# A change to a kernel

A Trainium2 kernel in Tile for eight cores. Each change is traced through the code before it is run; then its result is given, and at the end why.

## The inputs

From the reference program:

~~~python
D_MODEL = 1024
BATCH = 1
SEQ = 512
DEPTH = 1
CHUNK = 64
MIX_WIDTH = D_MODEL
A_HEADS = 8
A_KV_HEADS = 2
A_HEAD_DIM = 64
A_WIDTH = A_HEADS * A_HEAD_DIM
WINDOW = 128
WINDOW_CHUNKS = max(1, round(WINDOW / CHUNK))
B_HEADS = 4
B_KEY_DIM = 128
B_VAL_DIM = 128
B_WIDTH = B_HEADS * B_VAL_DIM
ROPE_BASE = 10000.0
GN_EPS = 1e-5
REL_BUCKETS = 32
REL_MAX_DIST = 128
N_GROUPS = 4
EXPERTS_PER_GROUP = 4
N_EXPERTS = N_GROUPS * EXPERTS_PER_GROUP
TOP_K_IN_GROUP = 2
D_EXPERT = 512
RMS_EPS = 1e-6
IN_SPLITS = [A_WIDTH, A_KV_HEADS * A_HEAD_DIM, A_KV_HEADS * A_HEAD_DIM,
             B_HEADS * B_KEY_DIM, B_HEADS * B_KEY_DIM, B_WIDTH, B_WIDTH]
IN_COLS = sum(IN_SPLITS)
kernel_name = "hymba_swa_sink_retention_hier_moe"
_drawn_inputs = setup_float32
def setup_float32(seed: int = 0) -> dict:
    key = jax.random.key(0)
    ks = jax.random.split(key, 17)
    f = jnp.float32
    nrm = lambda k, shape, s: jax.random.normal(k, shape, f) * s
    return {
        "x": nrm(ks[0], (BATCH, SEQ, D_MODEL), 1.0),
        "norm1_g": 1.0 + nrm(ks[1], (DEPTH, D_MODEL), 0.01),
        "w_in": nrm(ks[2], (DEPTH, D_MODEL, IN_COLS), D_MODEL ** -0.5),
        "attn_sinks": nrm(ks[3], (DEPTH, A_HEADS), 0.5),
        "rel_bias": nrm(ks[4], (REL_BUCKETS, A_HEADS), 0.5),
        "ret_gn_g": 1.0 + nrm(ks[5], (DEPTH, B_WIDTH), 0.01),
        "w_out": nrm(ks[6], (DEPTH, MIX_WIDTH, D_MODEL), MIX_WIDTH ** -0.5),
        "norm2_g": 1.0 + nrm(ks[7], (DEPTH, D_MODEL), 0.01),
        "router_group_w": nrm(ks[8], (DEPTH, D_MODEL, N_GROUPS), D_MODEL ** -0.5),
        "router_group_b": nrm(ks[9], (DEPTH, N_GROUPS), 0.01),
        "router_expert_w": nrm(ks[10], (DEPTH, D_MODEL, N_EXPERTS), D_MODEL ** -0.5),
        "router_expert_b": nrm(ks[11], (DEPTH, N_EXPERTS), 0.01),
        "w_gate": nrm(ks[12], (DEPTH, N_EXPERTS, D_MODEL, D_EXPERT), D_MODEL ** -0.5),
        "w_up": nrm(ks[13], (DEPTH, N_EXPERTS, D_MODEL, D_EXPERT), D_MODEL ** -0.5),
        "w_down": nrm(ks[14], (DEPTH, N_EXPERTS, D_EXPERT, D_MODEL), D_EXPERT ** -0.5),
        "final_norm_g": 1.0 + nrm(ks[15], (D_MODEL,), 0.01),
    }
def setup_float32(seed=0):
    import zlib
    import numpy as np
    out = dict(_drawn_inputs(seed))
    spreads = {}
    factors = {'norm1_g': 3.044,
     'attn_sinks': 64.0,
     'ret_gn_g': 5.344,
     'norm2_g': 4.455,
     'router_group_b': 36.768,
     'router_expert_b': 16.765,
     'final_norm_g': 32.846}
    for name, (base, spread) in spreads.items():
        noise = np.random.default_rng([zlib.crc32(name.encode()), seed]).standard_normal(out[name].shape)
        drawn = base * np.exp(spread * noise) if base else spread * noise
        out[name] = __import__('jax').numpy.asarray(drawn.astype(out[name].dtype))
    for name, factor in factors.items():
        out[name] = (out[name] * factor).astype(out[name].dtype)
    return out
def setup_inputs():
    return {k: jnp.asarray(v).astype(jnp.bfloat16) for k, v in setup_float32(0).items()}
~~~

## The kernel

This version passes the check below. Lines that stand in the diff are not repeated here, as marked.

~~~python
import math
import numpy as np
from concourse import mybir
import concourse.bass as bass
F32 = mybir.dt.float32
BF = mybir.dt.bfloat16
I32 = mybir.dt.int32
ALU = mybir.AluOpType
# ... lines 9 to 14 stand in the diff
        "w_gate": (None, CORES, None, None),
        "w_up": (None, CORES, None, None),
        "w_down": (None, CORES, None, None),
    }
def _bucket(rel):
    n = np.abs(rel)
    large = 8 + (
        np.log(np.maximum(n, 1).astype(np.float32) / np.float32(8))
        / np.float32(math.log(16))
        * np.float32(8)
    ).astype(np.int32)
    large = np.minimum(large, 15)
    return np.where(rel > 0, 16, 0) + np.where(n < 8, n, large)
def _tables():
    import ml_dtypes
    bf = ml_dtypes.bfloat16
    t = {}
    inv = (10000.0 ** (-np.arange(64, dtype=np.float32) / np.float32(64))).astype(np.float32)
    ang = (np.arange(512, dtype=np.float32)[:, None] * inv[None]).astype(np.float32)
    cos, sin = np.cos(ang.astype(np.float64)), np.sin(ang.astype(np.float64))
    rot = np.concatenate([cos, -sin, sin], axis=1).astype(np.float32)
    t["rot"] = np.ascontiguousarray(rot.reshape(4, 128, 192).transpose(1, 0, 2))
    m = np.arange(128)[:, None]
    n = np.arange(512)[None, :]
    dec = np.zeros((4, 128, 512), np.float64)
    for h in range(4):
        g = 1.0 - 2.0 ** (-5.0 - h)
        ok = (m // 64) <= (n // 64)
        dec[h] = np.where(ok, g ** np.abs(n - m), 0.0) * 128.0**-0.5
    t["dec"] = dec.astype(np.float32)
    rel = np.arange(-191, 128)
    t["onehot"] = (np.arange(32)[:, None] == _bucket(rel)[None, :]).astype(bf)
    q = np.arange(128)[:, None]
    col = np.arange(192)[None, :]
    jw = col - 64 * (q // 64)
    t["amask"] = np.where((jw >= 0) & (jw < 128), 0.0, -1e30).astype(np.float32)
    p = np.arange(128)
    c32 = np.zeros((128, 256), np.float32)
# ... lines 53 to 60 stand in the diff
    for a in range(4):
        for b in range(16):
            cb[np.arange(8) * 16 + b, 512 + a * 64 + a * 16 + b] = 1.0
    t["cb"] = cb.astype(bf)
    return t
def kernel(tc, ins, outs):
    nc = tc.nc
    pid = nc.partition_id()
    T = {k: nc.inline_tensor(v, name="tab_" + k) for k, v in _tables().items()}
    scr = nc.dram_tensor("bias_scratch", [128 * 319], F32, kind="Internal")
    x = ins["x"][0]
    w_in = ins["w_in"][0]
    out = outs[0][0]
    V, S, P, PE = nc.vector, nc.scalar, nc.gpsimd, nc.tensor
    from contextlib import ExitStack
# ... lines 76 to 94 stand in the diff
            (512 + 64 * (pid // 4), 320, 64),
# ... lines 96 to 121 stand in the diff
        g2b = T1([128, 8], BF, "g2b")
        P.dma_start(out=g2b[:], in_=ins["norm2_g"][0].rearrange("(k p) -> p k", p=128))
        rwb = T1([128, 8, 20], BF, "rwb")
        P.dma_start(out=rwb[:, :, 0:4], in_=ins["router_group_w"][0].rearrange("(k p) e -> p k e", p=128))
        P.dma_start(out=rwb[:, :, 4:20], in_=ins["router_expert_w"][0].rearrange("(k p) e -> p k e", p=128))
        rbb = T1([64, 20], BF, "rbb")
        P.dma_start(out=rbb[:, 0:4], in_=ins["router_group_b"][0:1, :].partition_broadcast(64))
# ... lines 129 to 137 stand in the diff
        for e in range(2):
# ... lines 139 to 157 stand in the diff
        P.tensor_tensor(rw[:], rwb[:], g2[:].unsqueeze(2).to_broadcast([128, 8, 20]), ALU.mult)
        rbias = T1([64, 20], F32, "rbias")
# ... lines 160 to 299 stand in the diff
        mh = T1([128, 4, 128], BF, "mh")
# ... lines 301 to 318 stand in the diff
        lg_ps = ps.tile([64, 20], F32, name="lgps", tag="a")
        for d in range(8):
# ... lines 321 to 335 stand in the diff
        S.activation(eg[:], lg[:, 0:4], ACT.Exp, bias=rt[:, 3:4], accum_out=rt[:, 4:5])
        pen = T1([64, 4], F32, "pen")
        V.tensor_scalar(pen[:], lg[:, 0:4], rt[:, 2:3], -1e30, ALU.is_lt, ALU.mult)
        em = T1([64, 16], F32, "em")
        V.tensor_tensor(
            em[:].rearrange("p (g e) -> p g e", g=4), lg[:, 4:20].rearrange("p (g e) -> p g e", g=4),
            pen[:].unsqueeze(2).to_broadcast([64, 4, 4]), ALU.add,
        )
        v8 = T1([64, 8], F32, "v8")
        V.max(v8[:], em[:])
# ... lines 346 to 362 stand in the diff
        V.tensor_scalar(mk[:], cw[:], 0.0, None, ALU.is_gt)
        pos_ps = ps.tile([128, 4, 2], F32, name="posps", tag="a")
        PE.matmul(pos_ps[:], lhsT=cb[:, 128:256], rhs=mk[:], start=True, stop=False)
        for s in range(3):
            n = 3 - s
            PE.matmul(
                pos_ps[:, s + 1 : 4, :], lhsT=cb[:, 256:384], rhs=mk[:, s : s + 1, :].to_broadcast([128, n, 2]), start=False, stop=s == 2
            )
        cnt_ps = ps.tile([128, 2], F32, name="cntps", tag="a")
        for s in range(4):
            PE.matmul(cnt_ps[:], lhsT=cb[:, 256:384], rhs=mk[:, s, :], start=s == 0, stop=s == 3)
        pm = T1([128, 4, 2], F32, "pm")
        V.tensor_scalar(pm[:], mk[:], -4096.0, 4096.0, ALU.mult, ALU.add)
        V.tensor_tensor(pm[:], pm[:], pos_ps[:], ALU.add)
# ... lines 377 to 429 stand in the diff
                            yp[:, h, :], lhsT=ac[:, f, :], rhs=wd[:, e, f, 512 * h : 512 * h + 512], start=f == 0, stop=f == 3
                        )
# ... lines 432 to 478 stand in the diff
~~~

## The check

Each version is built for the chip and then run in the instruction-level simulator with its race detector on. The run must end, and the outputs must be finite and agree with the reference within bounds. A version can fail by a data race, a semaphore race, a deadlock, NaN or inf, wrong values, a read of memory that it has not written, or a refusal by the build. The simulator fills memory that was never written with NaN and refuses most reads of bytes that still belong to an earlier tile. Tile gives a tile its slot at its first write; tiles of one tag take their slots in the order in which the code first writes them, while other ready work may be reordered; a deadlock over slots is found when the kernel is built. The race detector takes semaphore waits and drains, with what follows from them, as order. Queue order serves between TensorE's matmuls and transposes, except in the row-tile case below; on another engine it does not order a compute instruction's write after an earlier compute instruction's read, whatever the distance. It also counts as data races, when nothing orders them, two engines on one PSUM bank and 32-partition quadrant, reads included; two matmuls from different row tiles of one tiling mode into one bank and quadrant; and two Pool instructions in which different Q7 cores both read or both write the same 16 partitions, the cores being counted from each operand's start partition. A wait on an engine's compute instruction covers its earlier compute instructions. Most reads of SBUF or PSUM bytes last written under another tensor's name are refused, padding included.

## Change 1, to the kernel above

~~~diff
--- before.py
+++ after.py
@@ -9,6 +9,7 @@
 ACT = mybir.ActivationFunctionType
 AX = mybir.AxisListType
 CORES = ("core_a", "core_b", "hbm")
+CAP = 96
 G8 = [list(range(8))]
 def input_shard_spec():
     return {
@@ -53,8 +54,8 @@
     c32[:, 0:128] = np.eye(128)
     c32[:, 128:256] = ((p[:, None] % 16 == p[None, :] % 16) & (p[:, None] // 32 == p[None, :] // 32)) / 128.0
     t["c32"] = c32
+    t["ident"] = np.eye(128).astype(bf)
     cb = np.zeros((128, 4 * 128 + 256), np.float32)
-    cb[:, 0:128] = np.eye(128)
     cb[:, 128:256] = p[:, None] < p[None, :]
     cb[:, 256:384] = 1.0
     cb[:, 384:512] = p[None, :]
@@ -76,19 +77,20 @@
     with ExitStack() as es:
         cp = es.enter_context(tc.sbuf_pool(name="cp", bufs=1))
         wp = es.enter_context(tc.sbuf_pool(name="wp", bufs=2))
-        ps = es.enter_context(tc.psum_pool(name="ps", bufs=4))
-        pb = es.enter_context(tc.psum_pool(name="pb", bufs=2))
         def T1(shape, dt, name, tag=None):
             return cp.tile(shape, dt, name=name, tag=tag or name)
+        idb = T1([128, 128], BF, "idb")
         xt = T1([128, 4, 1024], BF, "xt", "s0")
-        for t in range(4):
-            nc.sync.dma_start(out=xt[:, t, :], in_=x[128 * t : 128 * t + 128, :])
-        cb = T1([128, 768], BF, "cb")
-        nc.scalar.dma_start(out=cb[:], in_=T["cb"][:, :])
         g1b = T1([128, 8], BF, "g1b")
+        nc.sync.dma_start(out=xt[:, 0, :], in_=x[0:128, :])
+        nc.sync.dma_start(out=xt[:, 1, :], in_=x[128:256, :])
+        nc.scalar.dma_start(out=idb[:], in_=T["ident"][:, :])
         nc.scalar.dma_start(out=g1b[:], in_=ins["norm1_g"][0].rearrange("(k p) -> p k", p=128))
+        nc.sync.dma_start(out=xt[:, 2, :], in_=x[256:384, :])
+        nc.sync.dma_start(out=xt[:, 3, :], in_=x[384:512, :])
         win = T1([128, 8, 576], BF, "win", "s3")
-        segs = [
+        wv = w_in.rearrange("(k p) c -> p k c", p=128)
+        for src, dst, n in (
             (768 + 128 * (pid // 2), 0, 128),
             (1280 + 128 * (pid // 2), 128, 128),
             (64 * pid, 256, 64),
@@ -96,26 +98,27 @@
             (640 + 64 * (pid // 4), 384, 64),
             (1792 + 64 * pid, 448, 64),
             (2304 + 64 * pid, 512, 64),
-        ]
-        wv = w_in.rearrange("(k p) c -> p k c", p=128)
-        for src, dst, n in segs:
+        ):
             nc.sync.dma_start(out=win[:, :, dst : dst + n], in_=wv[:, :, bass.ds(src, n)])
-        c32 = T1([128, 256], F32, "c32")
-        P.dma_start(out=c32[:], in_=T["c32"][:, :])
         oh = T1([32, 319], BF, "oh")
         P.dma_start(out=oh[:], in_=T["onehot"][:, :])
         rb = T1([32, 1], BF, "rb")
         P.dma_start(out=rb[:], in_=ins["rel_bias"][:, bass.ds(pid, 1)])
+        c32 = T1([128, 256], F32, "c32")
+        nc.sync.dma_start(out=c32[:], in_=T["c32"][:, :])
         rot = T1([128, 4, 192], F32, "rot")
-        P.dma_start(out=rot[:], in_=T["rot"][:, :, :])
-        amask = T1([128, 192], F32, "amask")
-        P.dma_start(out=amask[:], in_=T["amask"][:, :])
+        nc.sync.dma_start(out=rot[:], in_=T["rot"][:, :, :])
         sinkb = T1([128, 1], BF, "sinkb")
         P.dma_start(out=sinkb[:], in_=ins["attn_sinks"][0:1, bass.ds(pid, 1)].partition_broadcast(128))
         gnb = T1([128, 64], BF, "gnb")
         P.dma_start(out=gnb[:], in_=ins["ret_gn_g"][0:1, bass.ds(64 * pid, 64)].partition_broadcast(128))
+        amask = T1([128, 192], F32, "amask")
+        P.dma_start(out=amask[:], in_=T["amask"][:, :])
         dec = T1([128, 512], F32, "dec")
-        P.dma_start(out=dec[:], in_=T["dec"][bass.ds(pid // 2, 1)].rearrange("o m n -> (o m) n"))
+        nc.sync.dma_start(out=dec[:], in_=T["dec"][bass.ds(pid // 2, 1)].rearrange("o m n -> (o m) n"))
+        wo = T1([128, 8, 1024], BF, "wo")
+        nc.sync.dma_start(out=wo[0:64], in_=ins["w_out"][0, 0:512, :].rearrange("(r p) d -> p r d", p=64))
+        nc.sync.dma_start(out=wo[64:128], in_=ins["w_out"][0, 512:1024, :].rearrange("(r p) d -> p r d", p=64))
         xo = T1([64, 1024], BF, "xo")
         for a in range(4):
             P.dma_start(out=xo[16 * a : 16 * a + 16, :], in_=x[bass.ds(128 * a + 16 * pid, 16), :])
@@ -129,9 +132,8 @@
         P.dma_start(out=rbb[:, 4:20], in_=ins["router_expert_b"][0:1, :].partition_broadcast(64))
         gfb = T1([64, 1024], BF, "gfb")
         P.dma_start(out=gfb[:], in_=ins["final_norm_g"].rearrange("(o d) -> o d", o=1).partition_broadcast(64))
-        wo = T1([128, 8, 1024], BF, "wo")
-        nc.sync.dma_start(out=wo[0:64], in_=ins["w_out"][0, 0:512, :].rearrange("(r p) d -> p r d", p=64))
-        nc.sync.dma_start(out=wo[64:128], in_=ins["w_out"][0, 512:1024, :].rearrange("(r p) d -> p r d", p=64))
+        cb = T1([128, 768], BF, "cb")
+        P.dma_start(out=cb[:], in_=T["cb"][:, :])
         wg = T1([128, 2, 8, 512], BF, "wg")
         wu = T1([128, 2, 8, 512], BF, "wu")
         wd = T1([128, 2, 4, 1024], BF, "wd")
@@ -139,19 +141,150 @@
             nc.sync.dma_start(out=wg[:, e], in_=ins["w_gate"][0, e].rearrange("(k p) f -> p k f", p=128))
             nc.sync.dma_start(out=wu[:, e], in_=ins["w_up"][0, e].rearrange("(k p) f -> p k f", p=128))
             nc.sync.dma_start(out=wd[:, e], in_=ins["w_down"][0, e].rearrange("(k p) f -> p k f", p=128))
-        identb = cb[:, 0:128]
+        identb = idb[:]
         ident = c32[:, 0:128]
         mhalf = T1([128, 4], F32, "mhalf")
         V.memset(mhalf[:], -0.5)
         def rsqrt(o, i, eps):
             V.tensor_scalar(o, i, eps, None, ALU.add)
             P.tensor_tensor(o, o, mhalf[0 : o.shape[0], 0 : o.shape[1]], ALU.pow)
+        fp_ctx = tc.psum_pool(name="fp", bufs=6)
+        fp = fp_ctx.__enter__()
+        pj_ctx = tc.psum_pool(name="pjp", bufs=2)
+        pjp = pj_ctx.__enter__()
+        def PS(shape, name, dt=F32):
+            return fp.tile(shape, dt, name=name, tag="a")
         g1 = T1([128, 8], F32, "g1")
         V.tensor_scalar(g1[:], g1b[:], 32.0, None, ALU.mult)
+        xh = T1([128, 8, 512], BF, "xh", "s1")
+        xl = T1([128, 8, 512], BF, "xl", "s2")
+        ssq = T1([128, 4], F32, "ssq")
+        rs1 = T1([128, 4], F32, "rs1")
+        for t in range(2):
+            junk = wp.tile([128, 1024], BF, name="junk")
+            S.activation(junk[:], xt[:, t, :], ACT.Square, accum_out=ssq[:, t : t + 1])
+        for k in range(8):
+            tp = PS([128, 512], "tp", BF)
+            for t in range(4):
+                PE.transpose(tp[:, 128 * t : 128 * t + 128], xt[:, t, 128 * k : 128 * k + 128], identb)
+            S.activation(xh[:, k, :], tp[:], ACT.Copy, scale=g1[:, k : k + 1])
+            V.scalar_tensor_tensor(xl[:, k, :], tp[:], g1[:, k : k + 1], xh[:, k, :], ALU.mult, ALU.subtract)
+        for t in range(2, 4):
+            junk = wp.tile([128, 1024], BF, name="junk")
+            S.activation(junk[:], xt[:, t, :], ACT.Square, accum_out=ssq[:, t : t + 1])
+        for t in range(2):
+            rsqrt(rs1[:, 2 * t : 2 * t + 2], ssq[:, 2 * t : 2 * t + 2], 1024e-6)
+        fps = PS([128, 512], "fps")
+        PE.matmul(fps[:, 0:319], lhsT=rb[:].to_broadcast([32, 128]), rhs=oh[:], start=True, stop=True)
+        fsb = T1([128, 319], F32, "fsb")
+        V.tensor_copy(fsb[:], fps[:, 0:319])
+        P.dma_start(out=scr[:].rearrange("(q c) -> q c", c=319), in_=fsb[:])
+        bias = T1([128, 192], F32, "bias")
+        P.dma_start(out=bias[:], in_=scr[127 : 127 + 128 * 318].rearrange("(q c) -> q c", c=318)[:, 0:192])
+        P.tensor_tensor(bias[:], bias[:], amask[:], ALU.add)
         sink = T1([128, 1], F32, "sink")
         P.tensor_copy(sink[:], sinkb[:])
         gn = T1([128, 64], F32, "gn")
         P.tensor_scalar(gn[:], gnb[:], 0.5, None, ALU.mult)
+        snd = T1([128, 4, 192], F32, "snd")
+        qk = T1([128, 4, 256], F32, "qk", "qk")
+        pa = T1([128, 4, 128], F32, "pa")
+        pr = T1([128, 4, 192], F32, "pr")
+        qT = T1([128, 512], F32, "qT")
+        kT = T1([128, 512], F32, "kT")
+        aqT = T1([64, 512], F32, "aqT")
+        akT = T1([64, 512], F32, "akT")
+        sds, pts, sms = [], [], []
+        def proj(t, c0, c1, name):
+            pj = pjp.tile([128, 512], F32, name=name, tag="pj")
+            for k in range(8):
+                for i, src in enumerate((xh, xl)):
+                    PE.matmul(
+                        pj[:, 0 : c1 - c0], lhsT=src[:, k, 128 * t : 128 * t + 128], rhs=win[:, k, c0:c1],
+                        start=k == 0 and i == 0, stop=k == 7 and i == 1,
+                    )
+            return pj
+        for t in range(4):
+            pj = proj(t, 0, 384, "pjq")
+            r = rs1[:, t : t + 1]
+            S.activation(pa[:, t, :], pj[:, 256:384], ACT.Copy, scale=r)
+            tcs = wp.tile([128, 2, 2, 64], F32, name="tcs")
+            tsn = wp.tile([128, 2, 2, 64], F32, name="tsn")
+            pv = pj[:, 0:256].rearrange("p (g h d) -> p g h d", g=2, h=2)
+            cosb = rot[:, t, 0:64].unsqueeze(1).to_broadcast([128, 4, 64])
+            V.scalar_tensor_tensor(
+                tcs[:].rearrange("p g h d -> p (g h) d"), pj[:, 0:256].rearrange("p (g d) -> p g d", g=4), r, cosb, ALU.mult, ALU.mult
+            )
+            for h in range(2):
+                sb = rot[:, t, 64 + 64 * h : 128 + 64 * h].unsqueeze(1).to_broadcast([128, 2, 64])
+                V.scalar_tensor_tensor(tsn[:, :, h, :], pv[:, :, 1 - h, :], r, sb, ALU.mult, ALU.mult)
+            V.tensor_tensor(
+                qk[:, t, :], tcs[:].rearrange("p g h d -> p (g h d)"), tsn[:].rearrange("p g h d -> p (g h d)"), ALU.add
+            )
+            c = slice(128 * t, 128 * t + 128)
+            tqa = PS([64, 256], "tqa")
+            PE.transpose(tqa[:, 0:128], pa[:, t, 0:64], ident)
+            PE.transpose(tqa[:, 128:256], pa[:, t, 64:128], ident)
+            S.copy(aqT[:, c], tqa[:, 0:128])
+            S.copy(akT[:, c], tqa[:, 128:256])
+            lo = 64 if t == 0 else 0
+            sa = PS([128, 192], "sa")
+            PE.matmul(sa[:, lo:192], lhsT=aqT[:, c], rhs=akT[:, 128 * t - 64 + lo : 128 * t + 128], start=True, stop=True)
+            pt_ = T1([128, 256], F32, f"pt{t}")
+            P.memset(pt_[:, 0:64], 0.0)
+            V.scalar_tensor_tensor(pt_[:, 64 + lo : 256], sa[:, lo:192], 0.125, bias[:, lo:192], ALU.mult, ALU.add)
+            sm = T1([128, 8], F32, f"sm{t}")
+            V.tensor_reduce(sm[:, 0:1], pt_[:, 64 + lo : 256], AX.X, ALU.max)
+            V.tensor_scalar(sm[:, 1:2], sm[:, 0:1], sink[:], -1.0, ALU.max, ALU.mult)
+            S.activation(pt_[:, 64 + lo : 256], pt_[:, 64 + lo : 256], ACT.Exp, bias=sm[:, 1:2], accum_out=sm[:, 2:3])
+            S.activation(sm[:, 3:4], sink[:], ACT.Exp, bias=sm[:, 1:2])
+            V.tensor_tensor(sm[:, 4:5], sm[:, 2:3], sm[:, 3:4], ALU.add)
+            V.reciprocal(sm[:, 5:6], sm[:, 4:5])
+            sms.append(sm)
+            tq = PS([128, 256], "tq")
+            PE.transpose(tq[:, 0:128], qk[:, t, 0:128], ident)
+            PE.transpose(tq[:, 128:256], qk[:, t, 128:256], ident)
+            S.copy(qT[:, c], tq[:, 0:128])
+            V.tensor_copy(kT[:, c], tq[:, 128:256])
+            sp_ = PS([128, 512], "sps")
+            for m in range(t + 1):
+                PE.matmul(
+                    sp_[:, 128 * (t - m) : 128 * (t - m) + 128], lhsT=kT[:, 128 * m : 128 * m + 128], rhs=qT[:, c], start=True, stop=True
+                )
+            sd = T1([128, 128 * (t + 1)], F32, f"sd{t}")
+            V.tensor_tensor(sd[:], sp_[:, 0 : 128 * (t + 1)], dec[:, 0 : 128 * (t + 1)], ALU.mult)
+            sds.append(sd)
+            pT = PS([128, 256], "pT")
+            if t:
+                PE.transpose(pT[:, 0:128], pt_[:, 0:128], ident)
+            PE.transpose(pT[:, 128:256], pt_[:, 128:256], ident)
+            pTs = T1([128, 256], F32, f"pTs{t}")
+            a0 = 0 if t else 128
+            S.copy(pTs[:, a0:256], pT[:, a0:256])
+            pts.append(pTs)
+        for t in range(4):
+            pj = proj(t, 384, 576, "pjv")
+            r = rs1[:, t : t + 1]
+            S.activation(pr[:, t, :], pj[:, 0:192], ACT.Copy, scale=r)
+            th = wp.tile([128, 64], F32, name="th")
+            S.activation(th[:], pr[:, t, 128:192], ACT.Tanh, scale=0.5)
+            P.tensor_scalar(th[:], th[:], 1.0, None, ALU.add)
+            P.tensor_tensor(th[:], th[:], pr[:, t, 128:192], ALU.mult)
+            P.tensor_tensor(snd[:, t, 128:192], th[:], gn[:], ALU.mult)
+            ya = PS([128, 128], "ya")
+            if t:
+                PE.matmul(ya[:, 0:64], lhsT=pts[t][:, 0:128], rhs=pr[:, t - 1, 0:64], start=True, stop=False)
+            PE.matmul(ya[:, 0:64], lhsT=pts[t][:, 128:256], rhs=pr[:, t, 0:64], start=t == 0, stop=True)
+            for m in range(t + 1):
+                PE.matmul(
+                    ya[:, 64:128], lhsT=sds[t][:, 128 * (t - m) : 128 * (t - m) + 128], rhs=pr[:, m, 64:128], start=m == 0, stop=m == t
+                )
+            S.activation(snd[:, t, 0:64], ya[:, 0:64], ACT.Copy, scale=sms[t][:, 5:6])
+            V.tensor_copy(snd[:, t, 64:128], ya[:, 64:128])
+        pj_ctx.__exit__(None, None, None)
+        fp_ctx.__exit__(None, None, None)
+        ps = es.enter_context(tc.psum_pool(name="ps", bufs=4, reuse_waits="tile"))
+        pb = es.enter_context(tc.psum_pool(name="pb", bufs=2, reuse_waits="tile"))
         g2 = T1([128, 8], F32, "g2")
         P.tensor_scalar(g2[:], g2b[:], 32.0, None, ALU.mult)
         rw = T1([128, 8, 20], F32, "rw")
@@ -160,140 +293,42 @@
         P.tensor_copy(rbias[:], rbb[:])
         gf = T1([64, 1024], F32, "gf")
         P.tensor_scalar(gf[:], gfb[:], 32.0, None, ALU.mult)
-        fps = ps.tile([128, 512], F32, name="fps", tag="a")
-        PE.matmul(fps[:, 0:319], lhsT=rb[:].to_broadcast([32, 128]), rhs=oh[:], start=True, stop=True)
-        fsb = T1([128, 319], F32, "fsb")
-        V.tensor_copy(fsb[:], fps[:, 0:319])
-        nc.scalar.dma_start(out=scr[:].rearrange("(q c) -> q c", c=319), in_=fsb[:])
-        bias = T1([128, 192], F32, "bias")
-        nc.scalar.dma_start(out=bias[:], in_=scr[127 : 127 + 128 * 318].rearrange("(q c) -> q c", c=318)[:, 0:192])
-        P.tensor_tensor(bias[:], bias[:], amask[:], ALU.add)
-        xh = T1([128, 8, 512], BF, "xh", "s1")
-        xl = T1([128, 8, 512], BF, "xl", "s2")
-        for k in range(8):
-            tp = ps.tile([128, 512], BF, name="tp", tag="a")
-            for t in range(4):
-                PE.transpose(tp[:, 128 * t : 128 * t + 128], xt[:, t, 128 * k : 128 * k + 128], identb)
-            S.activation(xh[:, k, :], tp[:], ACT.Copy, scale=g1[:, k : k + 1])
-            V.scalar_tensor_tensor(xl[:, k, :], tp[:], g1[:, k : k + 1], xh[:, k, :], ALU.mult, ALU.subtract)
-        ssq = T1([128, 4], F32, "ssq")
-        rs1 = T1([128, 4], F32, "rs1")
-        for t in range(4):
-            junk = wp.tile([128, 1024], BF, name="junk")
-            S.activation(junk[:], xt[:, t, :], ACT.Square, accum_out=ssq[:, t : t + 1])
-        rsqrt(rs1[:], ssq[:], 1024e-6)
-        qk = T1([128, 4, 256], F32, "qk", "qk")
-        pr = T1([128, 4, 320], F32, "pr")
-        qT = T1([128, 512], F32, "qT")
-        kT = T1([128, 512], F32, "kT")
-        aqT = T1([64, 512], F32, "aqT")
-        akT = T1([64, 512], F32, "akT")
-        for t in range(4):
-            pj = pb.tile([128, 2, 512], F32, name="pj")
-            for k in range(8):
-                for i, src in enumerate((xh, xl)):
-                    st, sp = (k == 0 and i == 0), (k == 7 and i == 1)
-                    lw = src[:, k, 128 * t : 128 * t + 128]
-                    PE.matmul(pj[:, 0, 0:256], lhsT=lw, rhs=win[:, k, 0:256], start=st, stop=sp)
-                    PE.matmul(pj[:, 1, 0:320], lhsT=lw, rhs=win[:, k, 256:576], start=st, stop=sp)
-            r = rs1[:, t : t + 1]
-            S.activation(pr[:, t, :], pj[:, 1, 0:320], ACT.Copy, scale=r)
-            tcs = wp.tile([128, 2, 2, 64], F32, name="tcs")
-            tsn = wp.tile([128, 2, 2, 64], F32, name="tsn")
-            pv = pj[:, 0, 0:256].rearrange("p (g h d) -> p g h d", g=2, h=2)
-            cosb = rot[:, t, 0:64].unsqueeze(1).to_broadcast([128, 4, 64])
-            V.scalar_tensor_tensor(
-                tcs[:].rearrange("p g h d -> p (g h) d"), pj[:, 0, 0:256].rearrange("p (g d) -> p g d", g=4), r, cosb, ALU.mult, ALU.mult
-            )
-            for h in range(2):
-                sb = rot[:, t, 64 + 64 * h : 128 + 64 * h].unsqueeze(1).to_broadcast([128, 2, 64])
-                V.scalar_tensor_tensor(tsn[:, :, h, :], pv[:, :, 1 - h, :], r, sb, ALU.mult, ALU.mult)
-            V.tensor_tensor(
-                qk[:, t, :], tcs[:].rearrange("p g h d -> p (g h d)"), tsn[:].rearrange("p g h d -> p (g h d)"), ALU.add
-            )
-            c = slice(128 * t, 128 * t + 128)
-            tq = ps.tile([128, 512], F32, name="tq", tag="a")
-            PE.transpose(tq[:, 0:128], qk[:, t, 0:128], ident)
-            PE.transpose(tq[:, 128:256], qk[:, t, 128:256], ident)
-            PE.transpose(tq[0:64, 256:384], pr[:, t, 0:64], ident)
-            PE.transpose(tq[0:64, 384:512], pr[:, t, 64:128], ident)
-            V.tensor_copy(qT[:, c], tq[:, 0:128])
-            S.copy(kT[:, c], tq[:, 128:256])
-            V.tensor_copy(aqT[:, c], tq[0:64, 256:384])
-            S.copy(akT[:, c], tq[0:64, 384:512])
-        snd = T1([128, 4, 192], F32, "snd")
-        th = T1([128, 4, 64], F32, "th")
-        S.activation(th[:], pr[:, :, 256:320], ACT.Tanh, scale=0.5)
-        V.scalar_tensor_tensor(th[:], th[:], 1.0, pr[:, :, 256:320], ALU.add, ALU.mult)
-        P.tensor_tensor(snd[:, :, 128:192], th[:], gn[:].unsqueeze(1).to_broadcast([128, 4, 64]), ALU.mult)
-        sd = []
-        for m in range(4):
-            n = 512 - 128 * m
-            sp_ = ps.tile([128, 512], F32, name="sps", tag="a")
-            PE.matmul(sp_[:, 0:n], lhsT=kT[:, 128 * m : 128 * m + 128], rhs=qT[:, 128 * m : 512], start=True, stop=True)
-            d = T1([128, n], F32, f"sd{m}")
-            V.tensor_tensor(d[:], sp_[:, 0:n], dec[:, 0:n], ALU.mult)
-            sd.append(d)
-        op_ = ps.tile([128, 4, 64], F32, name="ops", tag="a")
-        for n in range(4):
-            for m in range(n + 1):
-                PE.matmul(
-                    op_[:, n, :], lhsT=sd[m][:, 128 * (n - m) : 128 * (n - m) + 128], rhs=pr[:, m, 192:256], start=m == 0, stop=m == n
-                )
-        S.copy(snd[:, :, 64:128], op_[:])
-        for t in range(4):
-            lo = 64 if t == 0 else 0
-            sa = ps.tile([128, 512], F32, name="sa", tag="a")
-            PE.matmul(
-                sa[:, lo:192], lhsT=aqT[:, 128 * t : 128 * t + 128], rhs=akT[:, 128 * t - 64 + lo : 128 * t + 128], start=True, stop=True
-            )
-            pt_ = wp.tile([128, 256], F32, name="pt_")
-            P.memset(pt_[:, 0:64], 0.0)
-            V.scalar_tensor_tensor(pt_[:, 64 + lo : 256], sa[:, lo:192], 0.125, bias[:, lo:192], ALU.mult, ALU.add)
-            sm = wp.tile([128, 8], F32, name="sm")
-            V.tensor_reduce(sm[:, 0:1], pt_[:, 64 + lo : 256], AX.X, ALU.max)
-            V.tensor_scalar(sm[:, 1:2], sm[:, 0:1], sink[:], -1.0, ALU.max, ALU.mult)
-            S.activation(pt_[:, 64 + lo : 256], pt_[:, 64 + lo : 256], ACT.Exp, bias=sm[:, 1:2], accum_out=sm[:, 2:3])
-            S.activation(sm[:, 3:4], sink[:], ACT.Exp, bias=sm[:, 1:2])
-            V.tensor_tensor(sm[:, 4:5], sm[:, 2:3], sm[:, 3:4], ALU.add)
-            V.reciprocal(sm[:, 5:6], sm[:, 4:5])
-            pT = ps.tile([128, 512], F32, name="pT", tag="a")
-            if t:
-                PE.transpose(pT[:, 0:128], pt_[:, 0:128], ident)
-            PE.transpose(pT[:, 128:256], pt_[:, 128:256], ident)
-            pTs = wp.tile([128, 256], F32, name="pTs")
-            a0 = 0 if t else 128
-            V.tensor_copy(pTs[:, a0:256], pT[:, a0:256])
-            ya = ps.tile([128, 512], F32, name="ya", tag="a")
-            if t:
-                PE.matmul(ya[:, 0:64], lhsT=pTs[:, 0:128], rhs=pr[:, t - 1, 128:192], start=True, stop=False)
-            PE.matmul(ya[:, 0:64], lhsT=pTs[:, 128:256], rhs=pr[:, t, 128:192], start=t == 0, stop=True)
-            S.activation(snd[:, t, 0:64], ya[:, 0:64], ACT.Copy, scale=sm[:, 5:6])
+        def warm(dep, n):
+            w = ps.tile([128, 512], F32, name="warm", tag="a")
+            m, kk = dep.shape[1], dep.shape[0]
+            for _ in range(n):
+                if dep.dtype == F32:
+                    PE.matmul(w[0:m, 0:256], lhsT=dep, rhs=c32[0:kk, 0:256], start=True, stop=True)
+                else:
+                    PE.matmul(w[0:m, :], lhsT=dep, rhs=wo[0:kk, 0, 0:512], start=True, stop=True)
         rcv = T1([128, 4, 192], F32, "rcv")
         with tc.collective(replica_groups=G8, shared_outs=[rcv[:]], sems=1) as cc:
             inc = cc.remote_dma_broadcast_einops(
                 rcv[:], snd[:], remote_sem=cc.sems[0], rearrange="R (S b) a f -> S (R b) a f", sizes={"b": 16}
             )
             cc.wait_inc(cc.sems[0], inc, acquire=[rcv[:]])
+        warm(snd[:, 3, 0:64], 3)
         st = T1([128, 4, 2], F32, "st")
         sq = T1([128, 4, 64], F32, "sq")
+        S.activation(sq[:], rcv[:, :, 64:128], ACT.Square)
         V.tensor_reduce(st[:, :, 0:1], rcv[:, :, 64:128], AX.X, ALU.add)
-        S.activation(sq[:], rcv[:, :, 64:128], ACT.Square)
         V.tensor_reduce(st[:, :, 1:2], sq[:], AX.X, ALU.add)
+        warm(rcv[:, 0, 0:64], 2)
         gps = ps.tile([128, 8], F32, name="gps", tag="a")
         PE.matmul(gps[:], lhsT=c32[:, 128:256], rhs=st[:].rearrange("p a s -> p (a s)"), start=True, stop=True)
         mu = T1([128, 4], F32, "mu")
         vr = T1([128, 4], F32, "vr")
         gv = gps[:].rearrange("p (a s) -> p a s", s=2)
         V.tensor_copy(mu[:], gv[:, :, 0])
-        V.tensor_tensor(vr[:], mu[:], mu[:], ALU.mult)
-        V.tensor_tensor(vr[:], gv[:, :, 1], vr[:], ALU.subtract)
-        rsqrt(vr[:], vr[:], 1e-5)
+        V.scalar_tensor_tensor(vr[:], mu[:], -1.0, mu[:], ALU.mult, ALU.mult)
+        V.scalar_tensor_tensor(vr[:], vr[:], 1e-5, gv[:, :, 1], ALU.add, ALU.add)
+        P.tensor_tensor(vr[:], vr[:], mhalf[:], ALU.pow)
         mix = T1([128, 4, 128], F32, "mix")
-        P.tensor_copy(mix[:, :, 0:64], rcv[:, :, 0:64])
+        S.copy(mix[:, :, 0:64], rcv[:, :, 0:64])
         V.tensor_tensor(mix[:, :, 64:128], rcv[:, :, 64:128], mu[:].unsqueeze(2).to_broadcast([128, 4, 64]), ALU.subtract)
+        V.tensor_tensor(mix[:, :, 64:128], mix[:, :, 64:128], rcv[:, :, 128:192], ALU.mult)
         V.tensor_tensor(mix[:, :, 64:128], mix[:, :, 64:128], vr[:].unsqueeze(2).to_broadcast([128, 4, 64]), ALU.mult)
-        V.tensor_tensor(mix[:, :, 64:128], mix[:, :, 64:128], rcv[:, :, 128:192], ALU.mult)
+        warm(mu[:, 0:4], 4)
         mT = ps.tile([128, 512], F32, name="mT", tag="a")
         for a in range(4):
             PE.transpose(mT[:, 128 * a : 128 * a + 128], mix[:, a, :], ident)
@@ -301,18 +336,20 @@
         ml = T1([128, 4, 128], BF, "ml")
         S.copy(mh[:].rearrange("p a c -> p (a c)"), mT[:])
         V.tensor_tensor(ml[:].rearrange("p a c -> p (a c)"), mT[:], mh[:].rearrange("p a c -> p (a c)"), ALU.subtract)
-        x1p = ps.tile([128, 8, 64], F32, name="x1p", tag="a")
-        for d in range(8):
-            PE.matmul(x1p[:, d, :], lhsT=xo[:, 128 * d : 128 * d + 128], rhs=identb[0:64, 0:64], start=True, stop=False)
-            for rr in range(8):
-                for i, src in enumerate((mh, ml)):
-                    PE.matmul(
-                        x1p[:, d, :].rearrange("p (a b) -> p a b", a=4), lhsT=wo[:, rr, 128 * d : 128 * d + 128],
-                        rhs=src[:, :, 16 * rr : 16 * rr + 16], start=False, stop=rr == 7 and i == 1,
-                    )
         x1T = T1([128, 8, 64], F32, "x1T")
-        S.copy(x1T[:, 0:4], x1p[:, 0:4])
-        V.tensor_copy(x1T[:, 4:8], x1p[:, 4:8])
+        for hf in range(2):
+            x1p = ps.tile([128, 4, 64], F32, name="x1p", tag="a")
+            for dd in range(4):
+                d = 4 * hf + dd
+                PE.matmul(x1p[:, dd, :], lhsT=xo[:, 128 * d : 128 * d + 128], rhs=identb[0:64, 0:64], start=True, stop=False)
+                for rr in range(8):
+                    for i, src in enumerate((mh, ml)):
+                        PE.matmul(
+                            x1p[:, dd, :].rearrange("p (a b) -> p a b", a=4), lhsT=wo[:, rr, 128 * d : 128 * d + 128],
+                            rhs=src[:, :, 16 * rr : 16 * rr + 16], start=False, stop=rr == 7 and i == 1,
+                        )
+            S.copy(x1T[:, 4 * hf : 4 * hf + 2], x1p[:, 0:2])
+            V.tensor_copy(x1T[:, 4 * hf + 2 : 4 * hf + 4], x1p[:, 2:4])
         x1t = pb.tile([64, 1024], F32, name="x1t", tag="pj")
         for d in range(8):
             PE.transpose(x1t[:, 128 * d : 128 * d + 128], x1T[:, d, :], ident)
@@ -321,15 +358,14 @@
             PE.matmul(lg_ps[:], lhsT=x1T[:, d, :], rhs=rw[:, d, :], start=d == 0, stop=d == 7)
         rt = T1([64, 16], F32, "rt")
         junk2 = T1([64, 1024], F32, "junk2", "qk")
-        S.activation(junk2[:], x1t[:], ACT.Square, accum_out=rt[:, 0:1])
-        rsqrt(rt[:, 1:2], rt[:, 0:1], 1024e-6)
+        for hf in range(2):
+            S.activation(junk2[:, 512 * hf : 512 * hf + 512], x1t[:, 512 * hf : 512 * hf + 512], ACT.Square, accum_out=rt[:, 9 + hf : 10 + hf])
+        V.scalar_tensor_tensor(rt[:, 0:1], rt[:, 9:10], 1024e-6, rt[:, 10:11], ALU.add, ALU.add)
+        P.tensor_tensor(rt[:, 1:2], rt[:, 0:1], mhalf[0:64, 0:1], ALU.pow)
         pay = T1([64, 1040], BF, "pay")
-        S.activation(pay[:, 0:512], x1t[:, 0:512], ACT.Copy, scale=rt[:, 1:2])
-        V.tensor_scalar(pay[:, 512:1024], x1t[:, 512:1024], rt[:, 1:2], None, ALU.mult)
-        x1b = T1([64, 1024], BF, "x1b")
-        S.copy(x1b[:], x1t[:])
         lg = T1([64, 20], F32, "lg")
         V.scalar_tensor_tensor(lg[:], lg_ps[:], rt[:, 1:2], rbias[:], ALU.mult, ALU.add)
+        S.activation(pay[:, 0:640], x1t[:, 0:640], ACT.Copy, scale=rt[:, 1:2])
         V.tensor_reduce(rt[:, 2:3], lg[:, 0:4], AX.X, ALU.max)
         V.tensor_scalar(rt[:, 3:4], rt[:, 2:3], -1.0, None, ALU.mult)
         eg = T1([64, 4], F32, "eg")
@@ -346,17 +382,22 @@
         V.tensor_scalar(rt[:, 5:6], v8[:, 0:1], -1.0, None, ALU.mult)
         ex = T1([64, 16], F32, "ex")
         S.activation(ex[:], em[:], ACT.Exp, bias=rt[:, 5:6])
+        V.tensor_scalar(pay[:, 640:1024], x1t[:, 640:1024], rt[:, 1:2], None, ALU.mult)
         exm = T1([64, 16], F32, "exm")
         V.scalar_tensor_tensor(exm[:], em[:], v8[:, 1:2], ex[:], ALU.is_ge, ALU.mult, accum_out=rt[:, 6:7])
         V.tensor_tensor(rt[:, 7:8], rt[:, 6:7], rt[:, 4:5], ALU.mult)
         V.reciprocal(rt[:, 8:9], rt[:, 7:8])
         V.tensor_scalar(pay[:, 1024:1040], exm[:], rt[:, 8:9], None, ALU.mult)
+        x1b = T1([64, 1024], BF, "x1b")
+        S.copy(x1b[:], x1t[:])
         al = T1([128, 4, 1040], BF, "al", "s1")
         with tc.collective(replica_groups=G8, shared_outs=[al[:]], sems=1) as cc:
             inc = cc.remote_dma_broadcast_einops(
                 al[:], pay[:], remote_sem=cc.sems[0], repeat="R (a b) c -> S (R b) a c", sizes={"b": 16}
             )
             cc.wait_inc(cc.sems[0], inc, acquire=[al[:]])
+        warm(lg[:, 0:20], 2)
+        warm(pay[:, 896:1024], 12)
         cw = T1([128, 4, 2], BF, "cw")
         V.tensor_copy(cw[:], al[:, :, bass.ds(1024 + 2 * pid, 2)])
         mk = T1([128, 4, 2], BF, "mk")
@@ -377,53 +418,57 @@
         cnt = T1([128, 1], I32, "cnt")
         V.tensor_reduce(cnt[:], cnt_ps[:], AX.X, ALU.max)
         Y = T1([128, 4, 1024], BF, "Y", "s0")
-        def moe(b, pool, first):
-            sel = pool.tile([128, 4, 2, 128], BF, name="sel")
-            for s in range(4):
-                for e in range(2):
-                    if b == 0:
-                        V.tensor_scalar(sel[:, s, e, :], cb[:, 384:512], pm[:, s, e : e + 1], None, ALU.is_equal)
-                    else:
-                        V.tensor_scalar(sel[:, s, e, :], cb[:, 384:512], 128.0 * b, pm[:, s, e : e + 1], ALU.add, ALU.is_equal)
-            hg = pool.tile([128, 8, 256], BF, name="hg")
-            for d in range(0, 8, 2):
-                hp = ps.tile([128, 2, 256], F32, name="hp", tag="a")
-                for j in range(2):
-                    for s in range(4):
-                        PE.matmul(
-                            hp[:, j, :], lhsT=al[:, s, 128 * (d + j) : 128 * (d + j) + 128],
-                            rhs=sel[:, s].rearrange("p e j -> p (e j)"), start=s == 0, stop=s == 3,
-                        )
-                S.activation(hg[:, d, :], hp[:, 0, :], ACT.Copy, scale=g2[:, d : d + 1])
-                V.tensor_scalar(hg[:, d + 1, :], hp[:, 1, :], g2[:, d + 1 : d + 2], None, ALU.mult)
-            ws_ps = ps.tile([128, 2], F32, name="wsps", tag="a")
+        def moe(base, C, pool, first):
+            sel = pool.tile([128, 4, 2, C], BF, name="sel")
+            hg = pool.tile([128, 2, 8, C], BF, name="hg")
+            sc = pool.tile([C, 2, 4, 128], BF, name="sc")
+            ys = pool.tile([C, 2, 1024], BF, name="ys")
             for e in range(2):
                 for s in range(4):
-                    PE.matmul(ws_ps[:, e : e + 1], lhsT=sel[:, s, e, :], rhs=cw[:, s, e : e + 1], start=s == 0, stop=s == 3)
-            ws = pool.tile([128, 2], F32, name="ws")
-            V.tensor_copy(ws[:], ws_ps[:])
-            scp = ps.tile([128, 2, 4, 128], BF, name="scp", tag="a")
+                    eng = V if e == 0 else P
+                    if base == 0:
+                        eng.tensor_scalar(sel[:, s, e, :], cb[:, 384 : 384 + C], pm[:, s, e : e + 1], None, ALU.is_equal)
+                    else:
+                        eng.tensor_scalar(sel[:, s, e, :], cb[:, 384 : 384 + C], float(base), pm[:, s, e : e + 1], ALU.add, ALU.is_equal)
             for e in range(2):
-                for s in range(4):
-                    PE.transpose(scp[:, e, s, :], sel[:, s, e, :], identb)
-            sc = pool.tile([128, 2, 4, 128], BF, name="sc")
-            for e in range(2):
-                V.tensor_scalar(sc[:, e], scp[:, e], ws[:, e : e + 1], None, ALU.mult)
-            ys = pool.tile([128, 2, 1024], BF, name="ys")
-            for e in range(2):
+                for d in range(0, 8, 4):
+                    hp = ps.tile([128, 4, C], F32, name="hp", tag="a")
+                    for j in range(4):
+                        for s in range(4):
+                            PE.matmul(
+                                hp[:, j, :], lhsT=al[:, s, 128 * (d + j) : 128 * (d + j) + 128], rhs=sel[:, s, e, :], start=s == 0, stop=s == 3
+                            )
+                    for j in range(4):
+                        if j % 2:
+                            S.activation(hg[:, e, d + j, :], hp[:, j, :], ACT.Copy, scale=g2[:, d + j : d + j + 1])
+                        else:
+                            V.tensor_scalar(hg[:, e, d + j, :], hp[:, j, :], g2[:, d + j : d + j + 1], None, ALU.mult)
                 gu = pb.tile([128, 2, 4, 128], F32, name="gu", tag="pj")
                 for f in range(4):
                     for i, w in enumerate((wg, wu)):
                         for k in range(8):
                             PE.matmul(
-                                gu[:, i, f, :], lhsT=w[:, e, k, 128 * f : 128 * f + 128], rhs=hg[:, k, 128 * e : 128 * e + 128],
+                                gu[:, i, f, 0:C], lhsT=w[:, e, k, 128 * f : 128 * f + 128], rhs=hg[:, e, k, :],
                                 start=k == 0, stop=k == 7,
                             )
-                sg = pool.tile([128, 4, 128], BF, name="sg")
-                S.activation(sg[:], gu[:, 0], ACT.Silu)
-                ac = pool.tile([128, 4, 128], BF, name="ac")
-                V.tensor_tensor(ac[:], gu[:, 1], sg[:], ALU.mult)
-                yp = pb.tile([128, 2, 512], F32, name="yp", tag="pj")
+                sg = pool.tile([128, 4, C], BF, name="sg")
+                S.activation(sg[:], gu[:, 0, :, 0:C], ACT.Silu)
+                ac = pool.tile([128, 4, C], BF, name="ac")
+                V.tensor_tensor(ac[:], gu[:, 1, :, 0:C], sg[:], ALU.mult)
+                if e == 0:
+                    ws_ps = ps.tile([C, 2], F32, name="wsps", tag="a")
+                    for e2 in range(2):
+                        for s in range(4):
+                            PE.matmul(ws_ps[:, e2 : e2 + 1], lhsT=sel[:, s, e2, :], rhs=cw[:, s, e2 : e2 + 1], start=s == 0, stop=s == 3)
+                    ws = pool.tile([C, 2], F32, name="ws")
+                    V.tensor_copy(ws[:], ws_ps[:])
+                    scp = ps.tile([C, 2, 4, 128], BF, name="scp", tag="a")
+                    for e2 in range(2):
+                        for s in range(4):
+                            PE.transpose(scp[:, e2, s, :], sel[:, s, e2, :], identb)
+                    for e2 in range(2):
+                        V.tensor_scalar(sc[:, e2], scp[:, e2], ws[:, e2 : e2 + 1], None, ALU.mult)
+                yp = pb.tile([C, 2, 512], F32, name="yp", tag="pj")
                 for h in range(2):
                     for f in range(4):
                         PE.matmul(
@@ -432,47 +477,55 @@
                 S.copy(ys[:, e, 0:512], yp[:, 0, :])
                 V.tensor_copy(ys[:, e, 512:1024], yp[:, 1, :])
             for s in range(4):
-                yo = pb.tile([128, 2, 512], F32, name="yo", tag="pj")
                 for h in range(2):
+                    hs = slice(512 * h, 512 * h + 512)
+                    yo = ps.tile([128, 512], F32, name="yo", tag="a")
                     for e in range(2):
-                        PE.matmul(
-                            yo[:, h, :], lhsT=sc[:, e, s, :], rhs=ys[:, e, 512 * h : 512 * h + 512], start=e == 0, stop=e == 1
-                        )
-                if first:
-                    S.copy(Y[:, s, 0:512], yo[:, 0, :])
-                    V.tensor_copy(Y[:, s, 512:1024], yo[:, 1, :])
-                else:
-                    V.tensor_tensor(Y[:, s, :], yo[:].rearrange("p h c -> p (h c)"), Y[:, s, :], ALU.add)
+                        PE.matmul(yo[:], lhsT=sc[:, e, s, :], rhs=ys[:, e, hs], start=e == 0, stop=e == 1)
+                    if not first:
+                        V.tensor_tensor(Y[:, s, hs], yo[:], Y[:, s, hs], ALU.add)
+                    elif h:
+                        S.copy(Y[:, s, hs], yo[:])
+                    else:
+                        V.tensor_copy(Y[:, s, hs], yo[:])
         mp = es.enter_context(tc.sbuf_pool(name="mp", bufs=1))
-        moe(0, mp, True)
+        moe(0, CAP, mp, True)
         nmax = nc.values_load(cnt[0:1, 0:1], min_val=0, max_val=512)
-        with tc.If(nmax > 128):
-            for b in range(1, 4):
-                moe(b, mp, False)
+        with tc.If(nmax > CAP):
+            b = CAP
+            while b < 512:
+                moe(b, min(128, 512 - b), mp, False)
+                b += 128
+        warm(Y[:, 0, 0:128], 2)
+        warm(Y[:, 3, 0:128], 8)
         yr = T1([128, 4, 1024], BF, "yr", "s2")
         with tc.collective(replica_groups=G8, shared_outs=[yr[:]], sems=1) as cc:
             inc = cc.remote_dma_broadcast_einops(
                 yr[:], Y[:], remote_sem=cc.sems[0], rearrange="R (S b) a c -> S (R b) a c", sizes={"b": 16}
             )
             cc.wait_inc(cc.sems[0], inc, acquire=[yr[:]])
+        fr = T1([64, 4], F32, "fr")
+        ob = T1([64, 2, 512], BF, "ob")
+        oa = T1([128, 2, 4, 512], BF, "oa", "s3")
+        junk3 = T1([64, 1024], F32, "junk3", "qk")
         zp = pb.tile([64, 2, 512], F32, name="zp", tag="pj")
         for h in range(2):
             hs = slice(512 * h, 512 * h + 512)
             PE.matmul(zp[:, h, :], lhsT=identb[0:64, 0:64], rhs=x1b[:, hs], start=True, stop=False)
             for a in range(4):
                 PE.matmul(zp[:, h, :], lhsT=cb[:, 512 + 64 * a : 576 + 64 * a], rhs=yr[:, a, hs], start=False, stop=a == 3)
-        zz = zp[:].rearrange("p h c -> p (h c)")
-        fr = T1([64, 2], F32, "fr")
-        junk3 = T1([64, 1024], F32, "junk3", "qk")
-        S.activation(junk3[:], zz, ACT.Square, accum_out=fr[:, 0:1])
-        rsqrt(fr[:, 1:2], fr[:, 0:1], 1024e-6)
-        ob = T1([64, 1024], BF, "ob")
-        V.scalar_tensor_tensor(ob[:], zz, fr[:, 1:2], gf[:], ALU.mult, ALU.mult)
-        oa = T1([128, 4, 1024], BF, "oa", "s3")
-        with tc.collective(replica_groups=G8, shared_outs=[oa[:]], sems=1) as cc:
-            inc = cc.remote_dma_broadcast_einops(
-                oa[:], ob[:], remote_sem=cc.sems[0], repeat="R (a b) c -> S (R b) a c", sizes={"b": 16}
-            )
-            cc.wait_inc(cc.sems[0], inc, acquire=[oa[:]])
-        for a in range(4):
-            nc.sync.dma_start(out=out[128 * a : 128 * a + 128, :], in_=oa[:, a, :])
+            S.activation(junk3[:, hs], zp[:, h, :], ACT.Square, accum_out=fr[:, h : h + 1])
+        V.scalar_tensor_tensor(fr[:, 2:3], fr[:, 0:1], 1024e-6, fr[:, 1:2], ALU.add, ALU.add)
+        P.tensor_tensor(fr[:, 3:4], fr[:, 2:3], mhalf[0:64, 0:1], ALU.pow)
+        for h in range(2):
+            V.scalar_tensor_tensor(ob[:, h], zp[:, h, :], fr[:, 3:4], gf[:, 512 * h : 512 * h + 512], ALU.mult, ALU.mult)
+        with tc.collective(replica_groups=G8, shared_outs=[oa[:]], sems=2) as cc:
+            for h in range(2):
+                inc = cc.remote_dma_broadcast_einops(
+                    oa[:, h], ob[:, h], remote_sem=cc.sems[h], repeat="R (a b) c -> S (R b) a c", sizes={"b": 16}
+                )
+            for h in range(2):
+                cc.wait_inc(cc.sems[h], inc, acquire=[oa[:, h]])
+        ov = out.rearrange("(a p) d -> p a d", p=128)
+        for h in range(2):
+            nc.sync.dma_start(out=ov[:, :, 512 * h : 512 * h + 512], in_=oa[:, h])
~~~

### Trace

1. The diff in order, without judgement.
 - `CAP = 96`. Table `ident` is new, and `cb[:, 0:128]` becomes zeros.
 - Pools `ps`/`pb` move down. `idb` is new, the loads are reordered, and several move between the `P`, scalar and sync queues.
 - PSUM pools `fp` (6) and `pjp` (2) serve the front half. RMS, bias table, projection, attention and retention are rewritten per `t`.
 - `ps` (4) and `pb` (2) open after them with `reuse_waits="tile"`. `warm` matmuls write unread tiles of tag "a".
 - Group-norm is refactored, `x1p` is split in two, and the sum of squares goes to `rt[:, 9:11]`. The `pay` split moves to column 640 and `x1b` moves later.
 - `moe(base, C, ...)` takes a variable capacity. Output is in halves, with `oa` as [128, 2, 4, 512] and two semaphores.

2. Does anything still read the zeroed identity in `cb`? `identb = idb[:]`, loaded from `T["ident"]` in bf16 with no cast. The printed uses of `cb` start at column 128, 256, 384 or 512. Every transpose uses `identb` or `c32[:, 0:128]`, so the zeros have no printed reader.

3. PSUM space. `fp` tiles are at most [128,512] F32, one bank, so six banks; `pj` is one bank times two. That is 8. After both exits, in stack order, `ps` takes 4 and `pb` 2 x 4096 B, which is 4 banks. Again 8. Slots: each `t` first writes `tqa, sa, tq, sps, pT` in PE order, and each one's readers need only earlier tiles, `bias`, `dec` or `rs1`. `bias` comes from `fps`, written before any `pj`. No tile waits for a later one.

4. The bias path: `P.dma_start(out=scr...)`, then a `P` load from `scr`. The Trainium skill's DMA page says one queue does not order a DMA that reads after one that writes; only the completion semaphore does. Tile tracks accesses per tensor and emits the wait for the write to `scr`, whichever queue issues it. The slice it reads from ends at 127 + 40704 = 40831 of 40832. `fsb` is written in full, 319 columns.

5. Front half, values. `win` columns: q/k rotary 0:256, attention q, k at 256:384 (`pa`), then 384:576 (`pr`: v, retention v, gate). For t=0, `lo`=64: `sa[:, 64:192]` from `akT[:, 0:128]`; `pt_` gets 0:64 and 128:256, leaving 64:128 unwritten. The transpose at t=0 takes only 128:256, `a0`=128, and `ya` uses only `pts[0][:, 128:256]`. For t=1, `akT[:, 64:256]`, all written. For t=3, `akT[:, 320:512]`. No unwritten column is read.

6. Retention: at t=3 the blocks are at 128*(3-m), m=0..3, multiplied by `dec[:, 0:512]`; `ya` reads the same block index. At t=0 there is one block. This equals the old `sd[m]` slice, since `dec` depends on n-m. In `ya`, the 64:128 group's start clears the bank's bits, but the 0:64 group has ended by then and its data stay. Is an accumulation interleaved? `proj` has one group per bank, and `sps` blocks are single matmuls. None is.

7. Gate: `th` = (tanh(x/2)+1)*x, times `gn`, which carries 0.5. `rsqrt` takes two columns at a time with `mhalf[0:128, 0:2]`. `S` writes all four `ssq` columns before these in code. Shapes agree.

8. Does `warm` read or write anything bad? `snd[:, 3, 0:64]` gives m=64, kk=128, rhs `c32[0:128, 0:256]`, fp32 on both sides. `lg[:, 0:20]` gives m=20, kk=64. `pay[:, 896:1024]` is bf16 with `wo[0:64, 0, 0:512]`, 2048 B, one bank. All operands are written earlier. The output is never read; reuse of the slot by a later PE write is queue-ordered, and all row tiles start at partition 0. The reads of `snd`, `pay` and `Y` beside the remote sends are reads against reads.

9. Group-norm: `vr` = -mu*mu, then (vr + 1e-5) + E2, then pow -0.5, as before. Only one PSUM input per Vector op. Multiplying by the gate before `vr` commutes. `rt[:, 0:1]` = (a + 1024e-6) + b; columns 9 and 10 have no other printed user.

10. PSUM readers on two engines, among others: `x1p` (S 0:2, V 2:4), `hp` (alternating), `x1t` (S 0:640 spans both banks, V 640:1024). Two engines on one bank and quadrant collide even when reading, as the Trainium skill's PSUM page says. Each pair is within one tile, and Tile serialises same-bank pairs of two engines within a tensor. `yo` has one evacuating reader per tile.

11. `moe` capacities: the first call covers 0..95. The loop: b=96 C=128, b=224 C=128, b=352 C=128, b=480 C=32, then 608 stops. Coverage is 0..511 without overlap. `sel` compares `cb[:, 384:384+C] + base` with `pm`; unmasked tokens are at 4096 or more. `If(nmax > 96)` matches: count 96 uses positions 0..95.

12. Banks in `moe`: `hp` 4*C*4 = 1536 or 2048 B; `gu` two 2048 B halves, of which only 0:C is written and read; `scp` 2*4*128*2 = 2048 B; `yp` two banks. `yo` has K=C rows of `sc` and `ys`, all C written. `mp` tags repeat with C 96, 128, 32, sized to the maximum. `P.tensor_scalar` on `sel` has SBUF operands only, full partitions, so each Q7 core keeps its own 16.

13. Can `pb` starve? `x1t` holds one slot until `S.copy(x1b, x1t)`, which needs nothing from `moe`; then `gu, yp, gu, yp` alternate, and `zp` follows. Each release depends on earlier PE work. `scp` and `wsps` come from `sel` and `cw`, ready before. No cycle forms.

14. SBUF: `cp` adds to about 171 KB (weights 65.5, `pt`/`sd`/`pTs` 13.3, the rest smaller), `wp` 8.7 KB, `mp` 14.3 KB: about 194 KB of 213 KB. The margin exceeds padding.

15. Tail: `ob[:, h]` [64,512] to `oa[:, h]` [128,4,512], `sems[0]` and `sems[1]` each with one send and one wait of the same `inc`. Could one semaphore's wait be met by the other's arrivals? They are separate. `ov` is [128,4,1024], so half h matches; both halves are acquired before the stores. `oa` takes the `win` slot through `shared_outs`, long after the last projection. `zp` groups lie in separate banks; `fr` columns 0..3 are written before being read.

16. Weighing: no step reached a fault. The riskiest new access is the first write of `ps`/`pb` tiles into banks just left by `fp`/`pjp`, under `reuse_waits="tile"`; Tile's release of each tile, which depends on all its accessors, closes it, though that option's inner workings are not printed. The second risk is the pair of sends in one collective, closed by separate semaphores. The forecast is a pass.

Verdict before the run: it passes the check (chance of passing: 82 in 100).

### Result

The version passed the check.

## Why change 1 passed

A near version produced NaN or inf:

~~~text
concourse.bass_interp.WorkerFailure: Worker process crashed during simulation: 1 (exit code 1), 2 (exit code 1), 3 (exit code 1), 4 (exit code 1), 5 (exit code 1), 6 (exit code 1), 7 (exit code 1), 8 (exit code 1)
Worker 1 raised bass_rust.NonfiniteError: the PE array's copy of I-640's weights has 32 nan elements, 0.1953125%
(The other workers' errors are in this exception's `raised`, and on stderr.)
~~~

From that version to this one:

~~~diff
--- before.py
+++ after.py
@@ -296,6 +296,10 @@
         def warm(dep, n):
             w = ps.tile([128, 512], F32, name="warm", tag="a")
+            m, kk = dep.shape[1], dep.shape[0]
             for _ in range(n):
-                PE.matmul(w[0 : dep.shape[1], :], lhsT=dep, rhs=wo[0 : dep.shape[0], 0, 0:512], start=True, stop=True)
+                if dep.dtype == F32:
+                    PE.matmul(w[0:m, 0:256], lhsT=dep, rhs=c32[0:kk, 0:256], start=True, stop=True)
+                else:
+                    PE.matmul(w[0:m, :], lhsT=dep, rhs=wo[0:kk, 0, 0:512], start=True, stop=True)
         rcv = T1([128, 4, 192], F32, "rcv")
         with tc.collective(replica_groups=G8, shared_outs=[rcv[:]], sems=1) as cc:
@@ -304,5 +308,5 @@
             )
             cc.wait_inc(cc.sems[0], inc, acquire=[rcv[:]])
-        warm(snd[:, 3, 0:64].bitcast(BF), 6)
+        warm(snd[:, 3, 0:64], 3)
         st = T1([128, 4, 2], F32, "st")
         sq = T1([128, 4, 64], F32, "sq")
@@ -310,5 +314,5 @@
         V.tensor_reduce(st[:, :, 0:1], rcv[:, :, 64:128], AX.X, ALU.add)
         V.tensor_reduce(st[:, :, 1:2], sq[:], AX.X, ALU.add)
-        warm(rcv[:, 0, 0:64].bitcast(BF), 3)
+        warm(rcv[:, 0, 0:64], 2)
         gps = ps.tile([128, 8], F32, name="gps", tag="a")
         PE.matmul(gps[:], lhsT=c32[:, 128:256], rhs=st[:].rearrange("p a s -> p (a s)"), start=True, stop=True)
@@ -325,5 +329,5 @@
         V.tensor_tensor(mix[:, :, 64:128], mix[:, :, 64:128], rcv[:, :, 128:192], ALU.mult)
         V.tensor_tensor(mix[:, :, 64:128], mix[:, :, 64:128], vr[:].unsqueeze(2).to_broadcast([128, 4, 64]), ALU.mult)
-        warm(mu[:, 0:4].bitcast(BF), 8)
+        warm(mu[:, 0:4], 4)
         mT = ps.tile([128, 512], F32, name="mT", tag="a")
         for a in range(4):
@@ -393,5 +397,5 @@
             )
             cc.wait_inc(cc.sems[0], inc, acquire=[al[:]])
-        warm(lg[:, 0:20].bitcast(BF), 4)
+        warm(lg[:, 0:20], 2)
         warm(pay[:, 896:1024], 12)
         cw = T1([128, 4, 2], BF, "cw")
~~~

The easiest place to break was the operand that `warm` feeds to the PE array. Its product is never read, so any tile looks acceptable as `dep`. The message shows otherwise: the run stops when "the PE array's copy of I-640's weights has 32 nan elements, 0.1953125%". 32 / 0.001953125 is 16384, a 128x128 array, and the message names the weights, not the output.

The near version passed float32 tiles as `.bitcast(BF)`. Each float32 then becomes two bf16 numbers. The upper half is a truncated copy of the value, but the lower half is the low mantissa bits read as sign, exponent and mantissa. When its eight exponent bits are all ones it is NaN, or inf if the seven mantissa bits are zero. Finite data can therefore give non-finite weights.

The passing kernel keeps the tile's own dtype: `if dep.dtype == F32:` multiplies by `c32[0:kk, 0:256]`, also float32, and the other branch pairs bf16 `pay` and `Y` slices with `wo`. The printed producers write every `dep` before its use. The deciding rule, that non-finite weights stop the run, comes from the message. Which of the four bitcast calls was I-640 is not printed; the `snd` or `rcv` one is likely, since each is 128x128 as bf16, against 128x8 for `mu` and 64x40 for `lg`. Each has 8192 low halves, and if their bits are spread evenly, one in 256 with an all-ones exponent makes about 32, the count in the message.

On a chip. No chip run of this version is shown, and a pass in the simulator leaves that open.

The trace in hindsight. The forecast was right. Step 8 decided it, checking that `dep` and the right operand share a dtype ("fp32 on both sides") and that "All operands are written earlier". It never asks whether a discarded product's weights must be finite, so it closes only part of the risk.

What step 8 says of the output and the slot, "The output is never read; reuse of the slot by a later PE write is queue-ordered, and all row tiles start at partition 0", holds, but it says nothing of the operands' values. Step 14's "about 194 KB of 213 KB" agrees with a sum over the printed tiles. Step 16 rests on the unprinted workings of `reuse_waits="tile"`; the pass settles that doubt for the simulator. Two of the trace's lists, for example, are incomplete, without effect. Step 2's start columns of `cb` leave out 576, 640 and 704, which `cb[:, 512 + 64 * a : 576 + 64 * a]` reaches, and none of these touches the zeros. Step 12's "1536 or 2048 B" for `hp` leaves out 512 B at C=32, which also fits one bank.

To carry over. When a dummy matmul is added to keep the PE busy, check that its weights are finite in the dtype they are read as; a float32 tile bitcast to bf16 can hold NaN patterns though every value is finite.
